# A change to a kernel

A Trainium2 kernel in raw Bass. Each change is traced through the code before it is run; then its result is given, and at the end why.

## The inputs

From the reference program:

~~~python
D_MODEL = 1024
BATCH = 1
SEQ = 512
DEPTH = 2
DEC_BATCH = 8
DEC_SEQ = 4
PAST_LEN = 4096
PAGE_SIZE = 128
MIX_WIDTH = D_MODEL
HG_HEADS = 4
HG_DK = MIX_WIDTH // 2 // HG_HEADS
HG_DV = HG_DK
RT_HEADS = 4
RT_DK = MIX_WIDTH // 2 // RT_HEADS
RT_DV = RT_DK
HG_W = HG_HEADS * HG_DK
RT_W = RT_HEADS * RT_DK
PROJ_COLS = 4 * HG_W + 4 * RT_W
SPLITS = [HG_W, 2 * HG_W, 3 * HG_W, 4 * HG_W, 4 * HG_W + RT_W, 4 * HG_W + 2 * RT_W, 4 * HG_W + 3 * RT_W]
N_META = 16
CHUNK = 64
CONV_W = 3
D_FF = 2816
ROPE_BASE = 10000.0
LN_EPS = 1e-5
F_EPS = 1e-6
ALPHA = (2 * DEPTH) ** 0.25
BETA = (8 * DEPTH) ** -0.25
kernel_name = 'hymba_hgrn2_retention_convffn_step'
_drawn_inputs = setup_inputs
def setup_inputs(seed: int = 0) -> dict:
    key = jax.random.key(seed)
    ks = jax.random.split(key, 24)
    f32 = jnp.float32
    def nrm(k, shape, s):
        return jax.random.normal(k, shape, f32) * s
    col_scale = jnp.concatenate([jnp.ones((2 * HG_W,), f32), jnp.full((HG_W,), BETA, f32), jnp.ones((HG_W,), f32),
                                 jnp.ones((2 * RT_W,), f32), jnp.full((RT_W,), BETA, f32), jnp.ones((RT_W,), f32)])
    return {
        'x_prompt': nrm(ks[0], (BATCH, SEQ, D_MODEL), 1.0),
        'x_sample': nrm(ks[1], (DEC_BATCH, DEC_SEQ, D_MODEL), 1.0),
        'state_hgrn': nrm(ks[2], (DEPTH, DEC_BATCH, HG_HEADS, HG_DK, HG_DV), 0.5),
        'state_ret': nrm(ks[3], (DEPTH, DEC_BATCH, RT_HEADS, RT_DK, RT_DV), 1.0),
        'state_conv': nrm(ks[4], (DEPTH, DEC_BATCH, CONV_W - 1, D_FF), 1.0),
        'meta_tokens': nrm(ks[5], (N_META, D_MODEL), 1.0),
        'emb_ln_g': 1.0 + nrm(ks[6], (D_MODEL,), 0.02),
        'emb_ln_b': nrm(ks[7], (D_MODEL,), 0.02),
        'lb_logits': nrm(ks[8], (DEPTH, HG_W), 0.5),
        'w_in': nrm(ks[9], (DEPTH, D_MODEL, PROJ_COLS), D_MODEL ** -0.5) * col_scale,
        'hg_norm_g': 1.0 + nrm(ks[10], (DEPTH, HG_W), 0.02),
        'rt_gn_g': 1.0 + nrm(ks[11], (DEPTH, RT_W), 0.02),
        'rt_gn_b': nrm(ks[12], (DEPTH, RT_W), 0.02),
        'w_o': nrm(ks[13], (DEPTH, MIX_WIDTH, D_MODEL), MIX_WIDTH ** -0.5 * BETA),
        'ln1_g': 1.0 + nrm(ks[14], (DEPTH, D_MODEL), 0.02),
        'ln1_b': nrm(ks[15], (DEPTH, D_MODEL), 0.02),
        'w_a': nrm(ks[16], (DEPTH, D_MODEL, D_FF), D_MODEL ** -0.5),
        'w_b': nrm(ks[17], (DEPTH, D_MODEL, D_FF), D_MODEL ** -0.5),
        'conv_w': nrm(ks[18], (DEPTH, CONV_W, D_FF), CONV_W ** -0.5),
        'conv_b': nrm(ks[19], (DEPTH, D_FF), 0.02),
        'w_down': nrm(ks[20], (DEPTH, D_FF, D_MODEL), D_FF ** -0.5 * BETA),
        'ln2_g': 1.0 + nrm(ks[21], (DEPTH, D_MODEL), 0.02),
        'ln2_b': nrm(ks[22], (DEPTH, D_MODEL), 0.02),
    }
def setup_inputs(seed=0):
    import zlib
    import numpy as np
    out = dict(_drawn_inputs(seed))
    spreads = {}
    factors = {'hg_norm_g': 8.0, 'rt_gn_g': 8.0, 'rt_gn_b': 8.0, 'conv_b': 8.0}
    for name, (base, spread) in spreads.items():
        noise = np.random.default_rng([zlib.crc32(name.encode()), seed]).standard_normal(out[name].shape)
        drawn = base * np.exp(spread * noise) if base else spread * noise
        out[name] = __import__('jax').numpy.asarray(drawn.astype(out[name].dtype))
    for name, factor in factors.items():
        out[name] = (out[name] * factor).astype(out[name].dtype)
    return out
~~~

## The kernel

This version passes the check below. Parts that the changes do not touch are left out, as marked.

~~~python
from contextlib import ExitStack
import concourse.bass as bass
import numpy as np
from concourse import mybir
F32 = mybir.dt.float32
F16 = mybir.dt.float16
ALU = mybir.AluOpType
ACT = mybir.ActivationFunctionType
P = 128
D_MODEL = 1024
DEPTH = 2
SEQ = 512
N_META = 16
# ... lines 14 to 22 left out
TP = N_META + SEQ
TS = DEC_BATCH * DEC_SEQ
T = TP + TS
HALF = T // 2
KT = D_MODEL // P
# ... lines 28 to 42 left out
TT5 = 5
R5 = T - 4 * P
TAIL = TP - 4 * P
# ... lines 46 to 53 left out
SCR_LN = (2, 1, 1)
# ... lines 55 to 59 left out
OT_LAYER = 2 + HEADS + 2 * HEADS
# ... lines 61 to 71 left out
def const_tables():
    cols, n = const_columns()
    tab = np.zeros((P, n), np.float32)
# ... lines 75 to 118 left out
class Scratch:
    def __init__(self, base, *done):
        self.full, self.bank = base[0], [base[1], base[2]]
        for d in done:
            self.full, self.bank = self.full + d[0], [self.bank[0] + d[1], self.bank[1] + d[2]]
    def job(self, bank):
        free = self.bank[bank]
        self.full, self.bank[bank] = self.full + 1, free + 1
        return self.full, free
def hybrid_decoder_step(nc, x_prompt, x_sample, state_hgrn, state_ret, state_conv, meta_tokens, emb_ln_g, emb_ln_b,
# ... lines 129 to 131 left out
    cols, n_const = const_columns()
# ... lines 133 to 148 left out
    with ExitStack() as ctx:
        def sb(name, shape, dt=F32):
            return ctx.enter_context(nc.sbuf_tensor(name, shape, dt))
        def sem(name):
            return ctx.enter_context(nc.semaphore(name))
        tab = sb("tab", [P, n_const])
        X = sb("X", [P, KT, T])
# ... lines 156 to 165 left out
        Fb, T1, T2, T3, B, Q, QS, QD, KE, E, V, G = (
# ... lines 167 to 174 left out
        PTR = part(RT_OFF[-1] + TAIL)
        SQ, R, TO = part(T), part(T), part(T)
        assert at[0] <= FT * T - D_FF
        CIN = shared[0:2 * DEC_BATCH, FT * T - D_FF:FT * T]
# ... lines 179 to 185 stand in the diff
        PTS = sb("PTS", [C, TP])
        PTSS = sb("PTSS", [TS, TS])
        RSB = sb("RSB", [P, P])
        KVS = sb("KVS", [P, TS])
# ... lines 190 to 197 left out
        CW2 = sb("CW2", [P, DEPTH * FT])
        LBT, OMLB = sb("LBT", [P, DEPTH * HEADS]), sb("OMLB", [P, DEPTH * HEADS])
        LE = sb("LE", [P, 6, HEADS])
# ... lines 201 to 206 stand in the diff
        decay_at, eps_at = cols["decay"][0], cols["eps"][0]
# ... lines 208 to 214 stand in the diff
        half_used = sem("half_used")
        acc_full = sem("acc_full")
        acc_read = [sem(f"acc_read{s}") for s in range(2)]
        scr_full = sem("scr_full")
        scr_read = [sem(f"scr_read{s}") for s in range(2)]
        ot_full, ot_read = sem("ot_full"), sem("ot_read")
# ... lines 221 to 227 stand in the diff
        ew_ready, v_ready, g_raw, g_clamped, g_sig, g_ready = (
            sem(n) for n in ("ew_ready", "v_ready", "g_raw", "g_clamped", "g_sig", "g_ready"))
        tok_ready, vx_ready, pts_ready, states_ready = sem("tok_ready"), sem("vx_ready"), sem("pts_ready"), sem("states_ready")
        decays_used = sem("decays_used")
        sn_decayed, e_ready = sem("sn_decayed"), sem("e_ready")
        sn_ready, s0_in, sn_stored, fin_stored, fin_ready = (
            sem("sn_ready"), sem("s0_in"), sem("sn_stored"), sem("fin_stored"), sem("fin_ready"))
        o_copied, oc_ready, hsq_ready, hr_ready = sem("o_copied"), sem("oc_ready"), sem("hsq_ready"), sem("hr_ready")
        to_ready, oh_ready, ol_ready = sem("to_ready"), sem("oh_ready"), sem("ol_ready")
        cin_in, cst_ready, a_ready, conv_ready, gelu_ready = (
            sem("cin_in"), sem("cst_ready"), sem("a_ready"), sem("conv_ready"), sem("gelu_ready"))
        ht_ready, hh_ready, h_ready, cso_ready, cso_stored = (
            sem("ht_ready"), sem("hh_ready"), sem("h_ready"), sem("cso_ready"), sem("cso_stored"))
        out_ready, out_stored = sem("out_ready"), sem("out_stored")
        def halves(ap):
            return ap.rearrange("p (a n) -> p a n", a=2)
        def base(l):
            return tuple(s + l * n for s, n in zip(SCR_START, SCR_LAYER))
        def scr_hg(l, p):
            return Scratch(base(l), SCR_LN, tuple(p * n for n in SCR_HG))
        def scr_rt(l, p):
            return Scratch(base(l), SCR_LN, tuple(HEADS * n for n in SCR_HG), tuple(p * n for n in SCR_RT))
        def scr_cin(l):
            return scr_rt(l, HEADS)
        def scr_ln1(l):
            return Scratch(tuple(scr_rt(l, HEADS).job(0)[:1]) + tuple(scr_rt(l, HEADS).bank), (0, 1, 0))
        def scr_cout(l):
            s = scr_ln1(l)
            return Scratch((s.full, *s.bank), SCR_LN)
        def bcast(ap, n):
            return ap.unsqueeze(2).to_broadcast([ap.shape[0], ap.shape[1], n])
        def level_halves(n, src=None):
            h, end = LEVELS[n], TP // (2 * LEVELS[n]) * 2 * LEVELS[n]
            v = (Z[:, n, 0:end] if src is None else src[:, 0:end]).rearrange("p (b t) -> p b t", t=2 * h)
            return v[:, :, 0:h], v[:, :, h:2 * h]
        block = ctx.enter_context(nc.Block())
        @block.sync
# ... lines 265 to 275 stand in the diff
                    sp.dma_start(dst, src).then_inc(stage_full[s], 16)
            def unit(s):
                return stage[:, s, :].rearrange("p (k c) -> p k c", k=KT)
            def load_sections(s, j, l, p, sections):
                load(s, j, [(unit(s)[:, :, P * n:P * n + P], w_in_v[:, ds(l * KT, KT), ds(p * P + sec * HEADS * P, P)])
                            for n, sec in enumerate(sections)])
            def load_columns(s, j, l, w, c):
                load(s, j, [(unit(s)[:, k:k + KT // 2, :], w[:, ds(l * KT + k, KT // 2), ds(c, 2 * P)])
                            for k in (0, KT // 2)])
# ... lines 285 to 288 left out
            sp.wait_ge(scr_full, 1)
            with sp.Fori(0, DEPTH) as l:
# ... lines 291 to 303 left out
                with sp.Fori(0, KT) as m:
# ... lines 305 to 307 left out
        def _(pool):
            for n, counter in enumerate((fin_stored, sn_stored, cso_stored)):
                pool.dma_start(unread[0:1, n:n + 1], consts[0:1, 0:1]).then_inc(counter, 16)
            nc.gpsimd.memset(PTS[:, :], 0.0).then_inc(pts_zero, 1)
            def move(ready, out, src, done):
# ... lines 313 to 323 stand in the diff
                move((ot_full, ot_done), S0b, s0_v[ds(l * SEQS + p, DEC_BATCH, HEADS)].rearrange("b k v -> k b v"), s0_in)
                pool.wait_ge(tok_ready, hh + 1)
                nc.gpsimd.tensor_tensor(VX[:, :, :], KVTS[:, 1:2, :].to_broadcast([TS, DEC_BATCH, P]), bcast(seqm[0:TS, :], P),
                                        ALU.mult).then_inc(vx_ready, 1)
                if kind == 0:
                    pool.wait_ge(s0_in, 16 * (hh + 1))
                    pool.wait_ge(sn_stored, 16 + 16 * hh)
                    nc.gpsimd.tensor_tensor(SNb, S0b, bcast(E[:, TP + DEC_SEQ - 1:T:DEC_SEQ], P), ALU.mult).then_inc(sn_decayed, 1)
# ... lines 332 to 347 stand in the diff
        @block.tensor
        def _(pe):
            mm = nc.tensor.matmul
            def transpose_params():
                pe.wait_ge(consts_in, 16)
                pe.wait_ge(params_in, 16 * N_PARAM_DMAS)
                for b, (at_, n) in enumerate(((0, ROWS01), (P, ROWS01), (2 * P, ROWS2))):
# ... lines 355 to 363 stand in the diff
                        pe.wait_ge(scr_read[bank], free)
                        for k in range(4):
# ... lines 366 to 377 stand in the diff
                    mm(SCR[:, h, 0:HALF], ones_ln, S2[:, h * HALF:(h + 1) * HALF], start=True, stop=True).then_inc(scr_full, 1)
            def products(acc, s, width, col, wk, xh, xl, xk, n, first, final, wait_k=None, between=()):
                for k in range(n):
# ... lines 381 to 391 left out
            def gemm_tile(l, j, s, c, half_tile, xh, xl, wait_k=None, between=()):
# ... lines 393 to 395 left out
                products(c, s, 2 * P, c * P, lambda k: k, xh, xl, 0, KT, True, True, wait_k, between).then_inc(acc_full, 1)
            def job(scr, bank):
                _, free = scr.job(bank)
                pe.wait_ge(scr_read[bank], free)
            def hg_steps(l, p, scr, slots):
# ... lines 401 to 407 left out
                def scores(n):
                    bank, first, second = HG_JOBS[n]
# ... lines 410 to 421 left out
                    last.then_inc(scr_full, 1)
                def transposes(n):
# ... lines 424 to 438 left out
                    last.then_inc(scr_full, 1)
                def state_steps(n):
# ... lines 441 to 447 left out
                    last.then_inc(scr_full, 1)
                def output(c):
                    if c == 0:
# ... lines 451 to 453 left out
                        pe.wait_ge(ot_read, 1 + l * OT_LAYER + 1 + p)
# ... lines 455 to 459 left out
                    if c == NC - 1:
                        sample_output(QD).then_inc(ot_full, 1)
                def mean_square(bank):
# ... lines 463 to 466 left out
                    mm(SCR[:, bank, 0:b - a], ones_h, SQ[:, a:b], start=True, stop=True).then_inc(scr_full, 1)
# ... lines 468 to 488 left out
            def rt_steps(l, p, scr):
                hh = l * 2 * HEADS + HEADS + p
                def transposes(bank, src):
# ... lines 492 to 497 left out
                    last.then_inc(scr_full, 1)
                def rest_transposes():
# ... lines 500 to 503 left out
                    last.then_inc(scr_full, 1)
                def scores(n):
# ... lines 506 to 512 left out
                    last.then_inc(scr_full, 1)
                def final_state():
# ... lines 515 to 519 left out
                    last.then_inc(scr_full, 1)
                def output(h):
                    if h == 0:
                        pe.wait_ge(pts_ready, hh + 1)
                        pe.wait_ge(s0_in, 16 * (hh + 1))
                        pe.wait_ge(ot_read, 1 + l * OT_LAYER + 1 + HEADS + 2 * p)
# ... lines 526 to 532 left out
                    if h == 1:
                        sample_output(QS).then_inc(ot_full, 1)
                def centre(bank):
# ... lines 536 to 539 left out
                    mm(SCR[:, bank, 0:b - a], center, SQ[:, a:b], start=True, stop=True).then_inc(scr_full, 1)
                def variance():
                    pe.wait_ge(hsq_ready, hh + 1)
                    pe.wait_ge(ot_read, 1 + l * OT_LAYER + 2 + HEADS + 2 * p)
                    mm(OT[:, 0, 0:SPLIT], ones_h, SQ[:, 0:SPLIT], start=True, stop=True)
                    mm(OT[:, 1, 0:REST], ones_h, SQ[:, SPLIT:T], start=True, stop=True).then_inc(ot_full, 1)
# ... lines 546 to 560 left out
            def conv_states(l):
# ... lines 562 to 565 left out
                last.then_inc(scr_full, 1)
            def output_projection(l, steps):
# ... lines 568 to 574 left out
                for slot, step in steps:
                    if slot // 2 >= 2 * (KT - 1):
                        step()
                conv_states(l)
                for c in range(2):
                    products(c, 0, 2 * P, c * P, lambda k: KT - 1, OH, OL, KT - 1, 1, False, True,
                             (ol_ready, (l + 1) * 2 * HEADS)).then_inc(acc_full, 1)
                for n in range(2, 8):
# ... lines 583 to 590 stand in the diff
                group(l, HEADS, hg_steps(l, HEADS - 1, scr_hg(l, HEADS - 1), HG_SLOTS_RT))
                with pe.Fori(0, HEADS - 1) as p:
                    group(l, p + HEADS + 1, rt_steps(l, p, scr_rt(l, p)))
                output_projection(l, rt_steps(l, HEADS - 1, scr_rt(l, HEADS - 1)))
                norm_stats(2 * l + 1, l * OT_LAYER + OT_LAYER - 1, scr_ln1(l))
# ... lines 596 to 601 left out
                for q in range(6):
                    bank = 1 - q % 2
                    _, free = scr.job(bank)
                    pe.wait_ge(scr_read[bank], free)
                    for f in range(4 * q, min(4 * q + 4, FT)):
                        last = nc.tensor.transpose(SCR[0:18, bank, (f - 4 * q) * P:(f - 4 * q + 1) * P], CSB[:, f, :], ident)
                    last.then_inc(scr_full, 1)
                with pe.Fori(0, KT // 2) as q:
                    for c in range(2):
                        j = l * SLOT_UNITS + 21 + 2 * q + c
                        pe.wait_ge(acc_read[c], 1 + l * ACC_TILES + D_TILE // 2 + q)
                        for s in range(2):
                            pe.wait_ge(w_lo[s], 1 + j + 1)
# ... lines 615 to 621 stand in the diff
                n = P if i < 4 else R5
                for q in range(2):
                    _, free = scr.job(q)
                    pe.wait_ge(scr_read[q], free)
                    for k in range(4):
                        last = nc.tensor.transpose(SCR[0:n, q, k * P:(k + 1) * P], X[:, 4 * q + k, i * P:i * P + n], ident)
                    last.then_inc(scr_full, 1)
# ... lines 629 to 635 stand in the diff
                loads.append((rows[CONV_W * FT:ROWS01, l, :], conv_b[l].rearrange("(f p) -> f p", p=P)))
            norms = [(emb_ln_g, emb_ln_b)] + [pr for l in range(DEPTH) for pr in ((ln1_g[l], ln1_b[l]), (ln2_g[l], ln2_b[l]))]
            for n, pr in enumerate(norms):
                for h, src in enumerate(pr):
                    loads.append((rows[16 * n + 8 * h:16 * n + 8 * h + 8, 2, :], src.rearrange("(k p) -> k p", p=P)))
            for at_, src in ((ROW_HG, hg_norm_g), (ROW_RG, rt_gn_g), (ROW_RB, rt_gn_b), (ROW_LB, lb_logits)):
                loads.append((rows[at_:at_ + 8, 2, :], src.rearrange("l (h p) -> (l h) p", p=P)))
# ... lines 643 to 648 stand in the diff
                f(WH[:, s, 0:width], stage[:, s, 0:width], ACT.Copy, scale=W_SCALE).then_inc(w_hi[s], 1)
            def squares(n, m, y):
                act.wait_ge(y_ready, y)
                act.wait_ge(sq_used, 1 + n * KT + m)
                src = X[:, m, :] if isinstance(m, int) else X[:, ds(m, 1), :].rearrange("p o t -> p (o t)")
                f(SQT[:, 0:T], src, ACT.Square).then_inc(sq_ready, 1)
# ... lines 655 to 669 stand in the diff
                    f(X[:, m, :], X[:, m, :], ACT.Identity, scale=g, bias=b).then_inc(ln_out, 1)
            def sigmoid(buf, width, done):
                f(buf[:, 0:width], buf[:, 0:width], ACT.Exp, scale=-1.0)
                act.drain()
# ... lines 674 to 676 left out
            def read_acc(buf, c, tile, done):
                act.wait_ge(acc_full, 1 + tile + 1)
                f(halves(buf[:, 0:T]), ACC[:, c, :, 0:HALF], ACT.Copy, scale=INV_W).then_inc(acc_read[c], 1)
                if done is not None:
                    act.drain().then_inc(done, 1)
            def hg_gate(l, p):
# ... lines 683 to 687 left out
                f(T3[:, 0:T], T1[:, 0:T], ACT.Ln, bias=1.0, scale=LBT[:, ds(n, 1)]).then_inc(lnf_parts, 1)
# ... lines 689 to 691 left out
                f(Fb[:, 0:T], Fb[:, 0:T], ACT.Copy, scale=OMLB[:, ds(n, 1)]).then_inc(k_ready, 1)
# ... lines 693 to 701 left out
            def hg_query(l, p):
# ... lines 703 to 706 left out
                f(E[:, 0:T], B[:, 0:T], ACT.Exp).then_inc(e_ready, 1)
# ... lines 708 to 710 left out
            def hg_a(l, p, scr):
                for bank, dst in ((1, KTOK), (0, VTOK)):
                    full, _ = scr.job(bank)
                    act.wait_ge(scr_full, full)
                    f(dst[0:C, 0:4 * P], SCR[0:C, bank, :], ACT.Copy).then_inc(scr_read[bank], 1)
                full, _ = scr.job(1)
                act.wait_ge(scr_full, full)
# ... lines 718 to 721 left out
                last.then_inc(scr_read[1], 1)
                full, _ = scr.job(0)
                act.wait_ge(scr_full, full)
                f(KVTS[:, :, :], SCR[0:TS, 0, 0:2 * P].rearrange("p (n v) -> p n v", n=2), ACT.Copy).then_inc(scr_read[0], 1)
                act.drain().then_inc(tok_ready, 1)
            def hg_c(l, p):
                act.wait_ge(ot_full, l * OT_LAYER + 2 + p)
                f(SQ[:, 0:SPLIT], OT[:, 0, 0:SPLIT], ACT.Square)
                f(SQ[:, SPLIT:T], OT[:, 1, 0:REST], ACT.Square).then_inc(hsq_ready, 1)
            def high_output(row, hh):
                act.wait_ge(to_ready, hh + 1)
                f(OH[:, ds(row, 1), :].rearrange("p o t -> p (o t)"), TO[:, :], ACT.Copy).then_inc(oh_ready, 1)
            eps_h = tab[:, eps_at + 5:eps_at + 6]
            def hg_d(l, p, scr):
                hh = l * 2 * HEADS + p
                act.wait_ge(g_ready, hh + 1)
                for bank, (a, b) in enumerate(((0, SPLIT), (SPLIT, T))):
                    full, _ = scr.job(bank)
                    act.wait_ge(scr_full, full)
                    f(R[:, a:b], SCR[:, bank, 0:b - a], ACT.Ln, bias=eps_h).then_inc(scr_read[bank], 1)
# ... lines 742 to 753 left out
            def rt_a(l, p, scr):
                k_at = cols["k_dec"][0]
                full, _ = scr.job(0)
                act.wait_ge(scr_full, full)
# ... lines 758 to 760 left out
                full, _ = scr.job(1)
                act.wait_ge(scr_full, full)
                f(VTOK[:, 0:4 * P], SCR[:, 1, :], ACT.Copy).then_inc(scr_read[1], 1)
                full, _ = scr.job(0)
# ... lines 765 to 772 left out
            def rt_b(l, p, scr):
                hh = l * 2 * HEADS + HEADS + p
                full, _ = scr.job(0)
# ... lines 776 to 829 left out
            act.wait_ge(scr_full, 1)
            for b, n in ((0, ROWS01), (1, ROWS01), (2, ROWS2)):
                last = f(par[:, b * P:b * P + n], SCR[:, 0, b * P:b * P + n], ACT.Copy)
            last.then_inc(scr_read[0], 1)
# ... lines 834 to 839 left out
            with act.Fori(0, DEPTH) as l:
# ... lines 841 to 854 left out
                full, _ = scr_cin(l).job(0)
                act.wait_ge(scr_full, full)
                f(CST[:, :, :], SCR[:, 0, 0:FT * 16].rearrange("p (f b) -> p f b", f=FT), ACT.Copy).then_inc(scr_read[0], 1)
# ... lines 858 to 868 left out
                with act.Fori(0, FT // 2) as i:
# ... lines 870 to 882 left out
                    for c in range(2):
                        act.wait_ge(ht_ready, n0 + c + 1)
                        f(HH[:, ds(2 * i + c, 1), :].rearrange("p o t -> p (o t)"), CX[c][:, 0:T], ACT.Copy).then_inc(hh_ready, 1)
                scr = scr_cout(l)
                for q in range(6):
                    bank = 1 - q % 2
                    full, _ = scr.job(bank)
                    w = (min(4 * q + 4, FT) - 4 * q) * P
                    act.wait_ge(scr_full, full)
                    f(CSO[:, 4 * q * P:4 * q * P + w], SCR[0:18, bank, 0:w], ACT.Copy).then_inc(scr_read[bank], 1)
                act.drain().then_inc(cso_ready, 1)
                def down(q, last):
                    for c in range(2):
                        split_hi(1, l * SLOT_UNITS + 21 + 2 * q + c, (acc_full, 1 + l * TILES + D_TILE + 2 * q + c), UNIT_D)
                        if not (last and c == 1):
                            split_hi(0, l * SLOT_UNITS + 22 + 2 * q + c, (half_used, l * KT + 2 * q + c + 1), UNIT_D)
                        squares(2 * l + 2, 2 * q + c, 2 + (2 * l + 1) * KT + 2 * q + c)
                with act.Fori(0, KT // 2 - 1) as q:
                    down(q, False)
                down(KT // 2 - 1, True)
            nc.scalar.preload_act_table_set("natural_log_exp_and_others")
            norm_apply(2 * DEPTH, DEPTH * OT_LAYER, last=True)
# ... lines 905 to 917 stand in the diff
                elif i < 4:
                    act.dma_start(yp[i * P - N_META:(i + 1) * P - N_META, :], XT[:, i, :]).then_inc(out_stored, 16)
                else:
                    act.dma_start(yp[4 * P - N_META:SEQ, :], XT[0:TAIL, 4, :]).then_inc(out_stored, 16)
                    act.dma_start(y_sample.rearrange("b t d -> (b t) d"), XT[TAIL:R5, 4, :]).then_inc(out_stored, 16)
            act.wait_ge(out_stored, 16 * 6)
        @block.vector
        def _(dve):
            tt, ts, stt = nc.vector.tensor_tensor, nc.vector.tensor_scalar, nc.vector.scalar_tensor_tensor
            def split_lo(s, j, width=UNIT):
                dve.wait_ge(w_hi[s], j + 1)
                stt(out=WL[:, s, 0:width], in0=stage[:, s, 0:width], scalar=W_SCALE, in1=WH[:, s, 0:width],
                    op0=ALU.mult, op1=ALU.subtract).then_inc(w_lo[s], 1)
            def row(m):
                return X[:, m, :] if isinstance(m, int) else X[:, ds(m, 1), :].rearrange("p o t -> p (o t)")
            def zero_sums():
                nc.vector.memset(S1[:, 0:T], 0.0)
# ... lines 935 to 941 stand in the diff
            def residual(l, n, m, c, tile):
                dve.wait_ge(acc_full, 1 + l * TILES + tile + 1)
                stt(out=halves(row(m)), in0=ACC[:, c, :, 0:HALF], scalar=INV_W / ALPHA, in1=halves(row(m)),
                    op0=ALU.mult, op1=ALU.add).then_inc(acc_read[c], 1)
                dve.drain().then_inc(y_ready, 1)
# ... lines 947 to 953 stand in the diff
                    tt(VAR[:, h * HALF:(h + 1) * HALF], SCR[:, h, 0:HALF], MSQ[:, h * HALF:(h + 1) * HALF],
                       ALU.subtract).then_inc(scr_read[h], 1)
# ... lines 956 to 964 stand in the diff
                        tt(XL[:, m - 2, :], X[:, m - 2, :], XH[:, m - 2, :], ALU.subtract).then_inc(x_ready, 1)
            def hg_gate(l, p, tile):
                n = l * HEADS + p
                dve.wait_ge(acc_full, 1 + tile + 1)
                ts(halves(Fb[:, 0:T]), ACC[:, 0, :, 0:HALF], INV_W, CLAMP, ALU.mult, ALU.max).then_inc(acc_read[0], 1)
                dve.drain().then_inc(f_ready, 1)
                dve.wait_ge(lnf_parts, n + 1)
                tt(Fb[:, 0:T], Fb[:, 0:T], T2[:, 0:T], ALU.add).then_inc(f2_ready, 1)
# ... lines 973 to 978 left out
            def hg_exponents(l, p):
# ... lines 980 to 988 left out
                tt(DK[:, :].rearrange("p (b t) -> p b t", t=A), B[:, 0:TP].rearrange("p (b t) -> p b t", t=A),
                   bcast(B[:, AT:TP:A], A), ALU.subtract).then_inc(diff_ready, 1)
            def hg_query(l, p, j, mixed, steps):
                n = l * HEADS + p
                dve.wait_ge(acc_read[1], 1 + l * ACC_TILES + 2 * p + 1)
                ts(T1[:, 0:T], Q[:, 0:T], CLAMP, None, ALU.max).then_inc(q_clamped, 1)
# ... lines 995 to 998 left out
                for m in range(len(LEVELS)):
                    left, _ = level_halves(m)
# ... lines 1001 to 1005 left out
                for m in range(len(LEVELS)):
                    _, right = level_halves(m)
# ... lines 1008 to 1013 left out
                if mixed is not None:
                    dve.wait_ge(ot_full, mixed)
                tt(QD[:, 0:T], Q[:, 0:T], E[:, 0:T], ALU.mult)
                dve.drain().then_inc(ew_ready, 1)
            def rotate(c, dst):
                tt(halves(T1[0:64, 0:T]), ACC[64:P, c, :, 0:HALF], halves(sinT[64:P, :]), ALU.mult)
                tt(halves(T1[64:P, 0:T]), ACC[0:64, c, :, 0:HALF], halves(sinT[0:64, :]), ALU.mult)
                tt(halves(T2[:, 0:T]), ACC[:, c, :, 0:HALF], halves(cosT), ALU.mult).then_inc(acc_read[c], 1)
# ... lines 1022 to 1026 left out
            def rt_query(l, p, j, tile, mixed):
                dve.wait_ge(acc_full, 1 + tile + 1)
                split_lo(0, j)
                if mixed is not None:
                    dve.wait_ge(ot_full, mixed)
# ... lines 1032 to 1038 left out
            def out_gate(hh):
                dve.wait_ge(g_sig, hh + 1)
                tt(G[:, 0:T], G[:, 0:T], R[:, :], ALU.mult).then_inc(g_ready, 1)
# ... lines 1042 to 1047 left out
            def add_sample_steps(scr, banks):
                for n, bank in enumerate(banks):
                    full, _ = scr.job(bank)
                    dve.wait_ge(scr_full, full)
                    w = SN[:, 512 * n:512 * (n + 1)]
                    tt(w, w, SCR[:, bank, :], ALU.add).then_inc(scr_read[bank], 1)
                dve.drain().then_inc(sn_ready, 1)
            def hg_scores(l, p, scr):
# ... lines 1056 to 1066 left out
                for n, (bank, first, second) in enumerate(HG_JOBS):
                    full, _ = scr.job(bank)
# ... lines 1069 to 1083 left out
            def hg_states(l, p, scr):
                hh = l * 2 * HEADS + p
                dve.wait_ge(fin_stored, 16 + 16 * hh)
                for n in range(2):
                    full, _ = scr.job(1 - n)
# ... lines 1089 to 1128 left out
            def rt_a(l, p, scr):
                hh = l * 2 * HEADS + HEADS + p
                bank = 1
                for job in RT_JOBS:
                    full, _ = scr.job(bank)
# ... lines 1134 to 1149 left out
            def rt_c(l, p, scr):
                for bank, (a, b) in ((1, (0, SPLIT)), (0, (SPLIT, T))):
                    full, _ = scr.job(bank)
                    dve.wait_ge(scr_full, full)
                    nc.vector.tensor_copy(TO[:, a:b], SCR[:, bank, 0:b - a]).then_inc(scr_read[bank], 1)
                dve.drain().then_inc(oc_ready, 1)
            def rt_d(l, p):
# ... lines 1157 to 1163 left out
                tt(TO[:, :], TO[:, :], G[:, 0:T], ALU.mult).then_inc(to_ready, 1)
# ... lines 1165 to 1228 left out
            scr = Scratch((1, 1, 0))
            for i in range(TT5):
                n = P if i < 4 else R5
                for q in range(2):
                    full, _ = scr.job(1 - q)
                    dve.wait_ge(scr_full, full)
                    nc.vector.tensor_copy(X[:, 4 * q:4 * q + 4, i * P:i * P + n],
# ... lines 1236 to 1241 stand in the diff
            with dve.Fori(0, DEPTH) as l:
                ot0 = l * OT_LAYER
                split_lo(0, l * SLOT_UNITS)
                norm_apply(2 * l, Scratch(base(l)))
# ... lines 1246 to 1267 left out
                with dve.Fori(0, FT // 2) as i:
# ... lines 1269 to 1287 left out
                    for c in range(2):
# ... lines 1289 to 1291 left out
                        stt(out=halves(cx[:, 0:T]), in0=ACC[:, c, :, 0:HALF], scalar=INV_W, in1=halves(cx[:, 0:T]),
                            op0=ALU.mult, op1=ALU.mult).then_inc(acc_read[c], 1)
                        dve.drain().then_inc(ht_ready, 1)
                    for c in range(2):
                        one = lambda t: t[:, ds(2 * i + c, 1), :].rearrange("p o t -> p (o t)")
                        dve.wait_ge(hh_ready, n0 + c + 1)
                        tt(one(HL), CX[c][:, 0:T], one(HH), ALU.subtract).then_inc(h_ready, 1)
# ... lines 1299 to 1303 left out
                            split_lo(0, l * SLOT_UNITS + 22 + 2 * q + c, UNIT_D)
                        residual(l, 2 * l + 2, 2 * q + c, c, D_TILE + 2 * q + c)
                with dve.Fori(0, KT // 2 - 1) as q:
# ... lines 1307 to 1312 stand in the diff
HG_SLOTS = ([1, 2, 3, 4, 5, 6, 7], [7, 8, 9, 10], [12, 13], [22, 22], [23, 23, 24, 24, 25, 25], [28, 28])
HG_SLOTS_RT = ([1, 2, 3, 4, 5, 6, 7], [8, 9, 10, 11], [12, 13], [14, 15], [19, 20, 21, 22, 23, 23], [27, 28])
REST_HG = TP - SPLIT
LEFT, RIGHT = CHUNKS[:3], CHUNKS[3:]
HG_JOBS = [(0, (1, RIGHT), (0, None)), (1, (1, LEFT), None), (0, (2, LEFT), None), (1, (2, RIGHT), (3, RIGHT)),
           (0, (3, LEFT), None), (1, (4, LEFT), None), (0, (4, RIGHT), None)]
RT_SLOTS = ([3, 4, 5], [6, 7, 8, 9, 10], [11], [12, 13], [15, 16], [21, 22], [28])
_INS = ['x_prompt', 'x_sample', 'state_hgrn', 'state_ret', 'state_conv', 'meta_tokens', 'emb_ln_g', 'emb_ln_b',
# ... lines 1321 to 1342 left out
~~~

## The check

Each version is built for the chip and then run in the instruction-level simulator with its race detector on. The run must end, and the outputs must be finite and agree with the reference within bounds. A version can fail by a data race, a semaphore race, a deadlock, NaN or inf, wrong values, a read of memory that it has not written, or a refusal by the build. The simulator fills memory that was never written with NaN and refuses most reads of bytes that still belong to an earlier tile. The race detector takes semaphore waits and drains, with what follows from them, as order. Queue order serves between TensorE's matmuls and transposes, except in the row-tile case below; on another engine it does not order a compute instruction's write after an earlier compute instruction's read, whatever the distance. It also counts as data races, when nothing orders them, two engines on one PSUM bank and 32-partition quadrant, reads included; two matmuls from different row tiles of one tiling mode into one bank and quadrant; and two Pool instructions in which different Q7 cores both read or both write the same 16 partitions, the cores being counted from each operand's start partition. A wait on an engine's compute instruction covers its earlier compute instructions. Most reads of SBUF or PSUM bytes last written under another tensor's name are refused, padding included.

## Change 1, to the kernel above

~~~diff
--- before.py
+++ after.py
@@ -179,7 +179,7 @@
         CSO = OHL[:, :, :].rearrange("p k t -> p (k t)").bitcast(F32)[0:2 + 2 * DEC_BATCH, 0:D_FF]
         XT = shared[:, 0:TT5 * D_MODEL].rearrange("p (i d) -> p i d", i=TT5)
         S0b, SNb = (t.rearrange("p (b v) -> p b v", b=DEC_BATCH) for t in (S0, SN))
-        S1, S2, SQT, MU, MSQ, VAR, RSTD, MR = B, Q, E, T1, T2, T3, QS, QD
+        S1, S2, SQT, MU, MSQ, VAR, RSTD = B, Q, E, T1, T2, T3, QS
         AX, CX = (T1, T2), (T3, Fb)
         VX = sb("VX", [TS, DEC_BATCH, P])
         KVTS = sb("KVTS", [TS, 2, P])
@@ -201,6 +201,7 @@
         def table(name):
             a, w = cols[name]
             return tab[:, a:a + w]
+        first_tables = cols["cos"][0]
         ident, ones_ln, ones_h, center = (table(n) for n in ("ident", "ones_ln", "ones_h", "center"))
         cosT, sinT, keep, mask32, seqm = (table(n) for n in ("cos", "sin", "keep", "mask32", "seq"))
         masks = table("masks").rearrange("p (n t) -> p n t", t=C)
@@ -208,7 +209,8 @@
         ACC = ctx.enter_context(nc.psum_tensor("ACC", [P, 2, 2, 512], F32))
         OT = ctx.enter_context(nc.psum_tensor("OT", [P, 2, 512], F32))
         SCR = ctx.enter_context(nc.psum_tensor("SCR", [P, 2, 512], F32))
-        consts_in, params_in, x_in = sem("consts_in"), sem("params_in"), sem("x_in")
+        consts_in, params_in = sem("consts_in"), sem("params_in")
+        x_in = [sem(f"x_in{i}") for i in range(3)]
         stage_full = [sem(f"stage_full{s}") for s in range(2)]
         w_hi = [sem(f"w_hi{s}") for s in range(2)]
         w_lo = [sem(f"w_lo{s}") for s in range(2)]
@@ -221,7 +223,7 @@
         params_ready, lb_max, lb_exp = sem("params_ready"), sem("lb_max"), sem("lb_exp")
         pts_zero = sem("pts_zero")
         y_ready, sq_ready, sq_used, sums_ready = sem("y_ready"), sem("sq_ready"), sem("sq_used"), sem("sums_ready")
-        mu_ready, var_ready, rstd_ready, mr_ready = sem("mu_ready"), sem("var_ready"), sem("rstd_ready"), sem("mr_ready")
+        mu_ready, msq_ready, var_ready, rstd_ready = sem("mu_ready"), sem("msq_ready"), sem("var_ready"), sem("rstd_ready")
         ln_mul, ln_sub, ln_out, x_ready = sem("ln_mul"), sem("ln_sub"), sem("ln_out"), sem("x_ready")
         f_ready, lnf_parts, f2_ready, k_ready = sem("f_ready"), sem("lnf_parts"), sem("f2_ready"), sem("k_ready")
         q_clamped, q_sig, diff_ready, exps_ready = sem("q_clamped"), sem("q_sig"), sem("diff_ready"), sem("exps_ready")
@@ -265,11 +267,11 @@
         def _(sp):
             xp = x_prompt.rearrange("b t d -> (b t) d")
             first = P - N_META
-            sp.dma_start(XT[0:N_META, 0, :], meta_tokens).then_inc(x_in, 16)
-            sp.dma_start(XT[N_META:P, 0, :], xp[0:first, :]).then_inc(x_in, 16)
-            sp.dma_start(XT[:, 1:4, :], xp[first:first + 3 * P, :].rearrange("(i p) d -> p i d", p=P)).then_inc(x_in, 16)
-            sp.dma_start(XT[0:TAIL, 4, :], xp[first + 3 * P:SEQ, :]).then_inc(x_in, 16)
-            sp.dma_start(XT[TAIL:R5, 4, :], x_sample.rearrange("b t d -> (b t) d")).then_inc(x_in, 16)
+            sp.dma_start(XT[0:N_META, 0, :], meta_tokens).then_inc(x_in[0], 16)
+            sp.dma_start(XT[N_META:P, 0, :], xp[0:first, :]).then_inc(x_in[0], 16)
+            sp.dma_start(XT[:, 1:4, :], xp[first:first + 3 * P, :].rearrange("(i p) d -> p i d", p=P)).then_inc(x_in[1], 16)
+            sp.dma_start(XT[0:TAIL, 4, :], xp[first + 3 * P:SEQ, :]).then_inc(x_in[2], 16)
+            sp.dma_start(XT[TAIL:R5, 4, :], x_sample.rearrange("b t d -> (b t) d")).then_inc(x_in[2], 16)
             def load(s, j, halves_):
                 sp.wait_ge(w_lo[s], 1 + j)
                 for dst, src in halves_:
@@ -313,11 +315,10 @@
                 pool.wait_ge(params_ready, 1)
                 pool.wait_ge(*ready)
                 pool.dma_start(out, src).then_inc(done, 16)
-            def norm_middle(n):
-                pool.wait_ge(mr_ready, n + 1)
+            def norm_centre(n):
+                pool.wait_ge(mu_ready, n + 1)
                 for m in range(KT):
-                    pool.wait_ge(ln_mul, n * KT + m + 1)
-                    nc.gpsimd.tensor_tensor(X[:, m, :], X[:, m, :], MR[:, 0:T], ALU.subtract).then_inc(ln_sub, 1)
+                    nc.gpsimd.tensor_tensor(X[:, m, :], X[:, m, :], MU[:, 0:T], ALU.subtract).then_inc(ln_sub, 1)
             def head_states(l, p, kind, s0_v, sn_v, fin_v, fin_src):
                 hh = l * 2 * HEADS + kind * HEADS + p
                 ot_done = l * OT_LAYER + 1 + (p if kind == 0 else HEADS + 2 * p)
@@ -332,16 +333,16 @@
                 move((fin_ready, hh + 1), fin_v[ds((l * HEADS + p) * P, P), :], fin_src, fin_stored)
                 move((sn_ready, hh + 1), sn_v[ds(l * SEQS + p, DEC_BATCH, HEADS)].rearrange("b k v -> k b v"), SNb, sn_stored)
             with pool.Fori(0, DEPTH) as l:
-                norm_middle(2 * l)
+                norm_centre(2 * l)
                 move((acc_full, 1 + l * TILES), CIN, cin_v[ds(l * 2 * DEC_BATCH, 2 * DEC_BATCH), :], cin_in)
                 with pool.Fori(0, HEADS) as p:
                     head_states(l, p, 0, s0_hg_v, sn_hg_v, fin_hg_v, SC[:, (NC - 1) * P:NC * P])
                 with pool.Fori(0, HEADS) as p:
                     head_states(l, p, 1, s0_rt_v, sn_rt_v, fin_rt_v, RSB[:, :])
-                norm_middle(2 * l + 1)
+                norm_centre(2 * l + 1)
                 move((cso_ready, l + 1), cp_v[ds(l * 2, 2), :], CSO[0:2, :], cso_stored)
                 move((cso_ready, l + 1), cs_v[ds(l * 2 * DEC_BATCH, 2 * DEC_BATCH), :], CSO[2:18, :], cso_stored)
-            norm_middle(2 * DEPTH)
+            norm_centre(2 * DEPTH)
             pool.wait_ge(fin_stored, 16 + 16 * DEPTH * 2 * HEADS)
             pool.wait_ge(sn_stored, 16 + 16 * DEPTH * 2 * HEADS)
             pool.wait_ge(cso_stored, 16 + 32 * DEPTH)
@@ -355,9 +356,10 @@
                     last = nc.tensor.transpose(SCR[:, 0, at_:at_ + n], rows[0:n, b, :], ident[0:n, 0:n])
                 last.then_inc(scr_full, 1)
             def transpose_x(scr):
-                pe.wait_ge(x_in, 5 * 16)
                 for i in range(TT5):
                     n = P if i < 4 else R5
+                    if i in (0, 1, 4):
+                        pe.wait_ge(x_in[(i + 2) // 3], (32, 16, 32)[(i + 2) // 3])
                     for q in range(2):
                         bank = 1 - q
                         _, free = scr.job(bank)
@@ -366,12 +368,19 @@
                             last = nc.tensor.transpose(SCR[:, bank, k * P:k * P + n],
                                                        XT[0:n, i, (4 * q + k) * P:(4 * q + k + 1) * P], ident[0:n, 0:n])
                         last.then_inc(scr_full, 1)
-            def norm_stats(n, ot, scr):
+            def norm_means():
+                pe.wait_ge(y_ready, 1)
+                for h in range(2):
+                    for m in range(KT):
+                        last = mm(OT[:, h, 0:HALF], ones_ln, X[:, m, h * HALF:(h + 1) * HALF], start=(m == 0), stop=(m == KT - 1))
+                last.then_inc(ot_full, 1)
+            def norm_stats(n, ot, scr, means=True):
                 pe.wait_ge(sums_ready, n + 1)
-                pe.wait_ge(ot_read, 1 + ot)
-                for h in range(2):
-                    last = mm(OT[:, h, 0:HALF], ones_ln, S1[:, h * HALF:(h + 1) * HALF], start=True, stop=True)
-                last.then_inc(ot_full, 1)
+                if means:
+                    pe.wait_ge(ot_read, 1 + ot)
+                    for h in range(2):
+                        last = mm(OT[:, h, 0:HALF], ones_ln, S1[:, h * HALF:(h + 1) * HALF], start=True, stop=True)
+                    last.then_inc(ot_full, 1)
                 for h in range(2):
                     _, free = scr.job(h)
                     pe.wait_ge(scr_read[h], free)
@@ -583,8 +592,9 @@
                     gemm_tile(l, j + n // 4, n // 2 % 2, n % 2, O_TILE // 2 + n // 2, OH, OL)
             transpose_params()
             transpose_x(Scratch((1, 1, 0)))
+            norm_means()
+            norm_stats(0, 0, Scratch(base(0)), means=False)
             with pe.Fori(0, DEPTH) as l:
-                norm_stats(2 * l, l * OT_LAYER, Scratch(base(l)))
                 group(l, 0)
                 with pe.Fori(0, HEADS - 1) as p:
                     group(l, p + 1, hg_steps(l, p, scr_hg(l, p), HG_SLOTS))
@@ -615,7 +625,7 @@
                             products(c, s, P, 0, lambda k: k, HH, HL, s * KD, KD, s == 0, s == 1,
                                      (h_ready, 1 + l * FT + s * KD + 1) if c == 0 else None
                                      ).then_inc(acc_full if s == 1 else half_used, 1)
-            norm_stats(2 * DEPTH, DEPTH * OT_LAYER, Scratch(base(DEPTH)))
+                norm_stats(2 * l + 2, (l + 1) * OT_LAYER, Scratch(base(l + 1)))
             scr = Scratch(base(DEPTH), SCR_LN)
             pe.wait_ge(ln_out, (2 * DEPTH + 1) * KT)
             for i in range(TT5):
@@ -629,7 +639,7 @@
         @block.scalar
         def _(act):
             f = nc.scalar.activation
-            act.dma_start(tab[:, :], consts).then_inc(consts_in, 16)
+            act.dma_start(tab[:, 0:first_tables], consts[:, 0:first_tables]).then_inc(consts_in, 16)
             loads = []
             for l in range(DEPTH):
                 loads.append((rows[0:CONV_W * FT, l, :], conv_w[l].rearrange("j (f p) -> (j f) p", p=P)))
@@ -643,6 +653,7 @@
             assert len(loads) == N_PARAM_DMAS
             for dst, src in loads:
                 act.dma_start(dst, src).then_inc(params_in, 16)
+            act.dma_start(tab[:, first_tables:n_const], consts[:, first_tables:n_const]).then_inc(consts_in, 16)
             def split_hi(s, j, used, width=UNIT):
                 act.wait_ge(*used)
                 act.wait_ge(stage_full[s], 32 * (j + 1))
@@ -655,15 +666,15 @@
             def norm_apply(n, ot, last=False):
                 act.wait_ge(ot_full, ot + 1)
                 src = OT[:, :, 0:HALF]
-                f(halves(MU[:, 0:T]), src, ACT.Copy)
+                f(halves(MU[:, 0:T]), src, ACT.Copy).then_inc(mu_ready, 1)
                 f(halves(MSQ[:, 0:T]), src, ACT.Square).then_inc(ot_read, 1)
-                act.drain().then_inc(mu_ready, 1)
+                act.drain().then_inc(msq_ready, 1)
                 act.wait_ge(var_ready, n + 1)
                 f(RSTD[:, 0:T], VAR[:, 0:T], ACT.Ln, bias=tab[:, ds(eps_at + n, 1)])
                 act.drain()
                 f(RSTD[:, 0:T], RSTD[:, 0:T], ACT.Exp, scale=-0.5).then_inc(rstd_ready, 1)
                 for m in range(KT):
-                    act.wait_ge(ln_sub, n * KT + m + 1)
+                    act.wait_ge(ln_mul, n * KT + m + 1)
                     g, b = (par[:, ds(n * 16 + 2 * P + m + 8 * h, 1)] for h in range(2))
                     if not last:
                         f(XH[:, m, :], X[:, m, :], ACT.Identity, scale=g, bias=b)
@@ -905,13 +916,12 @@
             scr = Scratch(base(DEPTH), SCR_LN)
             for i in range(TT5):
                 n = P if i < 4 else R5
-                for q in range(2):
-                    full, _ = scr.job(q)
-                    act.wait_ge(scr_full, full)
-                    last = f(XT[0:n, i, q * 512:(q + 1) * 512], SCR[0:n, q, :], ACT.Copy)
-                    last.then_inc(scr_read[q], 1)
+                full, _ = scr.job(0)
+                scr.job(1)
+                act.wait_ge(scr_full, full)
+                f(XT[0:n, i, 0:512], SCR[0:n, 0, :], ACT.Copy).then_inc(scr_read[0], 1)
                 act.drain().then_inc(out_ready, 1)
-                act.wait_ge(out_ready, i + 1)
+                act.wait_ge(out_ready, 2 * i + 2)
                 yp = y_prompt.rearrange("b t d -> (b t) d")
                 if i == 0:
                     act.dma_start(yp[0:P - N_META, :], XT[N_META:P, 0, :]).then_inc(out_stored, 16)
@@ -935,7 +945,8 @@
                 nc.vector.memset(S2[:, 0:T], 0.0)
                 dve.drain()
             def add_sums(n, m):
-                tt(S1[:, 0:T], S1[:, 0:T], row(m), ALU.add)
+                if not isinstance(n, int):
+                    tt(S1[:, 0:T], S1[:, 0:T], row(m), ALU.add)
                 dve.wait_ge(sq_ready, n * KT + m + 1)
                 tt(S2[:, 0:T], S2[:, 0:T], SQT[:, 0:T], ALU.add).then_inc(sq_used, 1)
                 dve.drain()
@@ -947,7 +958,7 @@
                 add_sums(n, m)
             def norm_apply(n, scr, last=False):
                 dve.drain().then_inc(sums_ready, 1)
-                dve.wait_ge(mu_ready, n + 1)
+                dve.wait_ge(msq_ready, n + 1)
                 for h in range(2):
                     full, _ = scr.job(h)
                     dve.wait_ge(scr_full, full)
@@ -956,9 +967,9 @@
                 dve.drain()
                 ts(VAR[:, 0:T], VAR[:, 0:T], 0.0, None, ALU.max).then_inc(var_ready, 1)
                 dve.wait_ge(rstd_ready, n + 1)
-                tt(MR[:, 0:T], MU[:, 0:T], RSTD[:, 0:T], ALU.mult).then_inc(mr_ready, 1)
                 for m in range(KT + 2):
                     if m < KT:
+                        dve.wait_ge(ln_sub, n * KT + m + 1)
                         tt(X[:, m, :], X[:, m, :], RSTD[:, 0:T], ALU.mult).then_inc(ln_mul, 1)
                     if m >= 2 and not last:
                         dve.wait_ge(ln_out, n * KT + m - 1)
@@ -1236,6 +1247,7 @@
                                           SCR[:, 1 - q, :].rearrange("p (k t) -> p k t", k=4)[:, :, 0:n]).then_inc(scr_read[1 - q], 1)
             dve.drain().then_inc(y_ready, 1)
             dve.wait_ge(pts_zero, 1)
+            dve.wait_ge(consts_in, 32)
             zero_sums()
             with dve.Fori(0, KT) as m:
                 add_sums(0, m)
@@ -1307,6 +1319,14 @@
                     down(q, False)
                 down(KT // 2 - 1, True)
             norm_apply(2 * DEPTH, Scratch(base(DEPTH)), last=True)
+            scr = Scratch(base(DEPTH), SCR_LN)
+            for i in range(TT5):
+                n = P if i < 4 else R5
+                scr.job(0)
+                full, _ = scr.job(1)
+                dve.wait_ge(scr_full, full)
+                nc.vector.tensor_copy(XT[0:n, i, 512:1024], SCR[0:n, 1, :]).then_inc(scr_read[1], 1)
+                dve.drain().then_inc(out_ready, 1)
 N_PARAM_DMAS = 2 * DEPTH + 2 * (2 * DEPTH + 1) + 4
 RT_JOBS = [[(0, 0, SPLIT, 0)], [(0, SPLIT, TP, 0)], [(1, P, TP, 0)],
            [(2, 2 * P, TP, 0), (3, 3 * P, TP, TP - 2 * P)], [(4, 4 * P, TP, 0)]]
~~~

### Trace

1. The diff, hunk by hunk.
 - `MR` (alias of `QD`) goes.
 - `first_tables = cols["cos"][0]` is new.
 - `x_in` becomes three semaphores.
 - `msq_ready` replaces `mr_ready`.
 - SP's five loads into `XT` increment `x_in[0]` (two), `x_in[1]` (one), `x_in[2]` (two).
 - Pool's `norm_middle` becomes `norm_centre`, which subtracts `MU` from `X` after `mu_ready`; its three calls are renamed.
 - `transpose_x` waits per group at i = 0, 1, 4.
 - `norm_means` (eight accumulating matmuls per half into `OT`) is new, and `norm_stats` gains `means`.
 - `norm_stats` calls move: n = 0 before the loop, n = 2l+2 to each trip's end.
 - ACT's load of `tab` splits in two, both on `consts_in`, with the parameter loads between.
 - ACT's `norm_apply` signals `mu_ready` from the Copy, `msq_ready` from the drain, and waits `ln_mul` instead of `ln_sub`.
 - ACT's output stage keeps bank 0; DVE takes bank 1; both increment `out_ready`.
 - DVE: `add_sums` skips `S1` for an integer n, `norm_apply` waits `msq_ready` and `ln_sub`, and `consts_in` 32 is awaited before `zero_sums`.

2. `x_in`. At i=0, (0+2)//3 = 0 and the wait is 32, the sum of two loads. At i=1 the index is 1 and the wait 16, one load. At i=4 the index is 2 and the wait 32, two loads. Each wait is the whole total of its semaphore, so no partial mixture meets it. Tiles 2 and 3 come with the load of `XT[:, 1:4, :]`. Closed.

3. `norm_means`. It waits `y_ready` 1, given by DVE's drain after the last copy into `X`. For h=0, m=0 has `start`, m=7 has `stop`, writing `OT[:, 0, 0:280]` (T = 560, HALF = 280); h=1 uses the other bank. Each group finishes before the next starts, in different banks, so no `first_mm` clears a live partial sum. Is an `ot_read` wait missing? The old wait was `1 + 0`, an initial credit whose source is left out; no printed line uses `OT` before this. The single `ot_full` increment keeps the count, and ACT waits `ot + 1` = 1. The operands are fp32, as `S1` was. The sum over eight m of `ones_ln` times `X[:, m]` equals `ones_ln` times the old `S1`. Closed.

4. Moved `norm_stats`. Old order: n = 0 at the head of trip 0, n = 2 at the head of trip 1, n = 4 after the loop. New order: n = 0 before trip 0; n = 2 with `(l+1)*OT_LAYER` and `base(l+1)` at the end of trip 0; n = 4 with `base(2)` at the end of trip 1. The PE instruction sequence and the counters match. With `means=False` the wait `sums_ready` 1 still guards `S2`. The `add_sums(0, m)` call has integer n, so `S1` is skipped only there; the printed loop residuals pass `2 * l + 2`, an expression. Closed.

5. The centring chain. ACT writes `MU` and increments `mu_ready`; Pool then writes `X[:, m, :]` in place. Could anyone still read the uncentred `X`? For n=0 the readers are PE's mean matmuls, which precede `ot_full`, and ACT's `squares`, which stand earlier on ACT, and a wait on ACT's Copy covers them. DVE no longer reads `X` there. For later n, `sums_ready` puts DVE's reads before the mean matmuls. Then DVE waits `ln_sub` n*KT+m+1 before its multiply, and ACT waits `ln_mul` n*KT+m+1 before the affine. Trips: m=0 needs 1, m=4 needs 5, m=7 needs 8, plus 8n.
 DVE's `XL` at m=2 needs `ln_out` for row 0, which needs only row 0's multiply, already issued. No cycle.
 The value (X − MU)·RSTD equals X·RSTD − MU·RSTD. `MU` is SBUF, legal for Pool, and all operands start at partition 0. Pool's last read of `T1` precedes `ln_sub` 8(n+1), awaited by DVE and, through `ln_mul`, by ACT, so later writers are ordered. `MSQ` reaches DVE through ACT's drain. Closed.

6. The constants. ACT issues
 `act.dma_start(tab[:, 0:first_tables], ...).then_inc(consts_in, 16)`, then the parameter loads, then
 `act.dma_start(tab[:, first_tables:n_const], ...).then_inc(consts_in, 16)`.
 No wait stands between the two. PE's first wait is `pe.wait_ge(consts_in, 16)`, then it reads `ident`. Before the change one DMA supplied the only 16 seen in print, so 16 meant that load complete. Now the total is 32 with both loads in flight. Can 16 be reached without the first load being complete? The Trainium skill's page "DMA: Bandwidth & Descriptors" says that each participating engine posts its own +1, that completion is not FIFO per issuing engine, and that two DMAs in flight on one semaphore can fill each other's counts. On HWDGE a copy using fewer than 16 engines has its remaining count written at once. So 15 from the first and 1 from the second, or all 16 from the second, meet the wait.

7. Does anything else order the pair? The following `params_in` wait counts only the parameter loads. It proves neither constants load, and it comes after the `consts_in` wait. Issue order on ACT places the parameter loads between the two, but does not order completion. The second DMA does not wait for PE either: nothing makes ACT wait between `params_in` issues and it. Thus the wait at 16 can be met by either load, and `ident` and `ones_ln` have no guarantee. That is a semaphore race on the first PE wait. The wait at 32 on DVE is the total and is sound. The printed order of columns is incomplete, so whether every table needed early lies below `first_tables` is not visible; the race does not depend on it.

8. Output stage. PE alternates bank 0 and bank 1 for each i; ACT's `scr.job(0); scr.job(1)` and DVE's same pair keep the full counts aligned: ACT waits the odd job, DVE the even one. Banks differ between the two engines, so no bank conflict. `XT` columns 0:512 and 512:1024 are disjoint.
 `out_ready` gets ACT's drain and DVE's drain; ACT waits 2i+2. At i=0 that is 2: one of each, or two of DVE's? DVE's second copy needs the PE's bank 1 job for i=1, which follows bank 0's job for i=1, which needs `scr_read[0]` from ACT's copy at i=0. That copy's increment precedes the drain's own, so DVE's second increment is not ordered after ACT's drain increment. Only program order on ACT puts its drain before its wait. If that is granted, ACT supplies i+1 and DVE must have supplied i+1, so the data are there; if not, this is a second place of the same kind. It comes at the end of the run.

9. Ranking. The mathematics, the moved statistics and the centring chain close. The certain fault is `consts_in`: a wait for 16 of 32 from two unordered DMAs, met at the first PE wait. The mixed counter `out_ready` is a weaker, later doubt. A data race on `ident` is the consequence of the same wait being ambiguous, so the forecast is a semaphore race at `consts_in`.

Verdict before the run: it fails with a semaphore race (chance of passing: 15 in 100).

### Result

The version failed with a semaphore race.

~~~text
SemaphoreRace: Activation (I-3254) increments semaphore 100:consts_in from 16 to 32 and is not ordered after PE (I-498)'s wait for it >= 16, which can be met by Activation (I-3235) (incremented it to 16) and also by this update: on hardware the wait may pass after either.
~~~

## Trying a fix

Steps 6 and 7 found it: PE's wait (I-498) for 16 can be met by Activation's I-3235, the first increment to 16, or by I-3254, raising 16 to 32. The halves of `tab` get separate semaphores; step 8's mixed `out_ready` gets the same split.

~~~diff
--- before.py
+++ after.py
@@ -210,5 +210,5 @@
         OT = ctx.enter_context(nc.psum_tensor("OT", [P, 2, 512], F32))
         SCR = ctx.enter_context(nc.psum_tensor("SCR", [P, 2, 512], F32))
-        consts_in, params_in = sem("consts_in"), sem("params_in")
+        consts_in, params_in, tables_in = sem("consts_in"), sem("params_in"), sem("tables_in")
         x_in = [sem(f"x_in{i}") for i in range(3)]
         stage_full = [sem(f"stage_full{s}") for s in range(2)]
@@ -241,5 +241,5 @@
         ht_ready, hh_ready, h_ready, cso_ready, cso_stored = (
             sem("ht_ready"), sem("hh_ready"), sem("h_ready"), sem("cso_ready"), sem("cso_stored"))
-        out_ready, out_stored = sem("out_ready"), sem("out_stored")
+        out_ready, out_right, out_stored = sem("out_ready"), sem("out_right"), sem("out_stored")
         def halves(ap):
             return ap.rearrange("p (a n) -> p a n", a=2)
@@ -654,5 +654,5 @@
             for dst, src in loads:
                 act.dma_start(dst, src).then_inc(params_in, 16)
-            act.dma_start(tab[:, first_tables:n_const], consts[:, first_tables:n_const]).then_inc(consts_in, 16)
+            act.dma_start(tab[:, first_tables:n_const], consts[:, first_tables:n_const]).then_inc(tables_in, 16)
             def split_hi(s, j, used, width=UNIT):
                 act.wait_ge(*used)
@@ -922,5 +922,6 @@
                 f(XT[0:n, i, 0:512], SCR[0:n, 0, :], ACT.Copy).then_inc(scr_read[0], 1)
                 act.drain().then_inc(out_ready, 1)
-                act.wait_ge(out_ready, 2 * i + 2)
+                act.wait_ge(out_ready, i + 1)
+                act.wait_ge(out_right, i + 1)
                 yp = y_prompt.rearrange("b t d -> (b t) d")
                 if i == 0:
@@ -1248,5 +1249,5 @@
             dve.drain().then_inc(y_ready, 1)
             dve.wait_ge(pts_zero, 1)
-            dve.wait_ge(consts_in, 32)
+            dve.wait_ge(tables_in, 16)
             zero_sums()
             with dve.Fori(0, KT) as m:
@@ -1327,5 +1328,5 @@
                 dve.wait_ge(scr_full, full)
                 nc.vector.tensor_copy(XT[0:n, i, 512:1024], SCR[0:n, 1, :]).then_inc(scr_read[1], 1)
-                dve.drain().then_inc(out_ready, 1)
+                dve.drain().then_inc(out_right, 1)
 N_PARAM_DMAS = 2 * DEPTH + 2 * (2 * DEPTH + 1) + 4
 RT_JOBS = [[(0, 0, SPLIT, 0)], [(0, SPLIT, TP, 0)], [(1, P, TP, 0)],
~~~

Each constants semaphore now has one load, so 16 means that load complete; DVE still orders the later tables before `sums_ready`. `out_ready` and `out_right` each have one incrementing engine, whose later increments follow the counted ones. Two semaphores are added. The remaining risk is a left-out reader of the later tables before DVE's wait, or a fault that the first stop hid. A pass is likely. Chance of passing: 82 in 100.

The patched version passed the check.

The run confirms that the patched version passes; it was not run on a chip. The patch cures the fault: each of the two constants semaphores has one printed load, and both loads may still be in flight together. It gives up nothing of the change. The `out_right` split had no run of its own, so this pass does not show that it was needed. The printed code shows no further place to mend.

## Why change 1 failed

The rule is that of a wait for at least a count: an increment that could meet the wait in place of one that it counted is safe only when it is ordered after the wait or after the increments that the wait counted. The second table load is neither. Before the change, one load of all of `tab` was the only printed increment of this semaphore. A chip could be harmed too: PE may read stale `ident`. No run on a chip shows it.

The trace in hindsight. The forecast was right. Steps 6 and 7 decided it and hold: one finds the wait below the total, the other rules out the `params_in` wait as an order between the loads. The 18 parameter loads fit exactly between the two increments' ids, 3235 and 3254.

Step 8's doubt about `out_ready` was not settled by a run. The first run stopped at `consts_in`, and the patched version no longer has the wait `2 * i + 2`.

Step 3 left the initial credit of `ot_read` to unprinted lines, and step 7 did the same for the column order. The patched version keeps both and passes.

To carry over. When one DMA is split into several on the same semaphore, recheck every wait on it: a wait below the new total, with the loads unordered, does not say which load has landed.
